# A change to a kernel

A Trainium2 kernel in Tile. Each change is traced through the code before it is run; then its result is given, and at the end why.

## The inputs

From the reference program:

~~~python
D_MODEL = 1024
BATCH = 1
SEQ = 2048
DEPTH = 1
GLA_WIDTH = D_MODEL // 2
DIFF_WIDTH = D_MODEL - GLA_WIDTH
GLA_HEADS = 4
GLA_DV = GLA_WIDTH // GLA_HEADS
GLA_DK = GLA_DV // 2
GLA_QK = GLA_HEADS * GLA_DK
GLA_GATE_RANK = 16
GLA_GATE_NORM = 16.0
GLA_CHUNK = 64
DIFF_HEADS = 4
DIFF_DV = DIFF_WIDTH // DIFF_HEADS
DIFF_DQK = DIFF_DV // 2
DIFF_QK = DIFF_HEADS * 2 * DIFF_DQK
Q_BLOCK = 128
ROPE_THETA = 10000.0
D_FF = 4 * D_MODEL
EPS = 1e-6
N_ADA = 6
PROJ_SIZES = (GLA_QK, GLA_QK, GLA_WIDTH, GLA_GATE_RANK, GLA_WIDTH, DIFF_QK, DIFF_QK, DIFF_WIDTH)
PROJ_WIDTH = sum(PROJ_SIZES)
kernel_name = "hybrid_gla_diffattn_parallel_block"
_drawn_inputs = setup_inputs
def setup_inputs(seed: int = 0) -> dict:
    key = jax.random.key(seed)
    ks = jax.random.split(key, 24)
    f32 = jnp.float32
    def nrm(k, shape, scale):
        return jax.random.normal(k, shape, f32) * scale
    def gain(k, shape):
        return 1.0 + 0.02 * jax.random.normal(k, shape, f32)
    offsets = jax.random.randint(ks[2], (BATCH, 1), 0, 1024, dtype=jnp.int32)
    positions = offsets + jnp.arange(SEQ, dtype=jnp.int32)[None, :]
    return {
        "x": nrm(ks[0], (BATCH, SEQ, D_MODEL), 1.0),
        "c": nrm(ks[1], (BATCH, D_MODEL), 1.0),
        "positions": positions,
        "ada_w": nrm(ks[3], (DEPTH, D_MODEL, N_ADA * D_MODEL), D_MODEL ** -0.5),
        "ada_b": nrm(ks[4], (DEPTH, N_ADA * D_MODEL), 0.02),
        "pre_norm_mix": gain(ks[5], (DEPTH, D_MODEL)),
        "post_norm_mix": gain(ks[6], (DEPTH, D_MODEL)),
        "w_in": nrm(ks[7], (DEPTH, D_MODEL, PROJ_WIDTH), D_MODEL ** -0.5),
        "gla_gate_w": nrm(ks[8], (DEPTH, GLA_GATE_RANK, GLA_QK), GLA_GATE_RANK ** -0.5),
        "gla_gate_b": nrm(ks[9], (DEPTH, GLA_QK), 0.1),
        "gla_norm": gain(ks[10], (DEPTH, GLA_DV)),
        "lambda_q1": nrm(ks[11], (DEPTH, DIFF_DQK), 0.1),
        "lambda_k1": nrm(ks[12], (DEPTH, DIFF_DQK), 0.1),
        "lambda_q2": nrm(ks[13], (DEPTH, DIFF_DQK), 0.1),
        "lambda_k2": nrm(ks[14], (DEPTH, DIFF_DQK), 0.1),
        "diff_norm": gain(ks[15], (DEPTH, DIFF_DV)),
        "w_out": nrm(ks[16], (DEPTH, D_MODEL, D_MODEL), D_MODEL ** -0.5),
        "pre_norm_mlp": gain(ks[17], (DEPTH, D_MODEL)),
        "post_norm_mlp": gain(ks[18], (DEPTH, D_MODEL)),
        "w_up": nrm(ks[19], (DEPTH, D_MODEL, D_FF), D_MODEL ** -0.5),
        "w_down": nrm(ks[20], (DEPTH, D_FF, D_MODEL), D_FF ** -0.5),
    }
def setup_inputs(seed=0):
    import zlib
    import numpy as np
    out = dict(_drawn_inputs(seed))
    spreads = {}
    factors = {'pre_norm_mix': 3.6,
     'post_norm_mix': 4.775,
     'gla_norm': 6.727,
     'lambda_k1': 4.77,
     'lambda_q2': 5.39,
     'lambda_k2': 7.916,
     'diff_norm': 8.0,
     'pre_norm_mlp': 5.91,
     'post_norm_mlp': 6.343}
    for name, (base, spread) in spreads.items():
        noise = np.random.default_rng([zlib.crc32(name.encode()), seed]).standard_normal(out[name].shape)
        drawn = base * np.exp(spread * noise) if base else spread * noise
        out[name] = __import__('jax').numpy.asarray(drawn.astype(out[name].dtype))
    for name, factor in factors.items():
        out[name] = (out[name] * factor).astype(out[name].dtype)
    return out
~~~

## The kernel

This version passes the check below. Parts that the changes do not touch are left out, as marked.

~~~python
import math
from contextlib import ExitStack
import concourse.bass as bass
import concourse.tile as tile
from concourse import mybir
from concourse.masks import make_identity
from concourse._compat import with_exitstack
F32 = mybir.dt.float32
F32R = mybir.dt.float32r
BF16 = mybir.dt.bfloat16
I32 = mybir.dt.int32
AF = mybir.ActivationFunctionType
ALU = mybir.AluOpType
AX = mybir.AxisListType
PSUM = bass.MemoryType.PSUM
DRAM = bass.MemoryType.DRAM
P = 128
S = 2048
D = 1024
NK = D // P
NH = 4
DFF = 4096
EPS = 1e-6
NT = S // 512
NTOK = S // P
LAM_INIT = 0.8 - 0.6 * math.exp(-0.3 * 0)
GNORM = 16.0
NEG = -3.0e38
HALVES = (64, 32, 16, 8, 4, 2, 1)
MIN_DECAY = 1.0e-17
# ... lines 31 to 33 left out
WL = 2
RA = 1.0
RB = 1.0
RC = 0.75
# ... lines 38 to 41 left out
MAGIC = 12582912.0
PI_LO = 3.1415925
@with_exitstack
def tile_hybrid_block(
    ctx, tc, x, c, pos, inv_freq, ada_w, ada_b, pre_mix, post_mix, w_in, w_lr,
    gate_w, gate_b, gla_norm, lams, diff_norm, w_out, pre_mlp, post_mlp, w_up, w_down, out,
):
    nc = tc.nc
    dram = ctx.enter_context(tc.tile_pool(name="dram", bufs=1, space=DRAM))
    const = ctx.enter_context(tc.tile_pool(name="const", bufs=1))
    kS = [dram.tile([4, P, S], F32, name=f"kS{h}") for h in range(2)]
    qS = [dram.tile([4, P, S], F32, name=f"qS{h}") for h in range(2)]
    vS = [dram.tile([P, NTOK, 2, P], F32, name=f"vS{q}") for q in range(2)]
    ropeS = [dram.tile([2, P, 512], F32, name=f"ropeS{t}") for t in range(NT)]
    gvS = [dram.tile([P, 4, 512], F32, name=f"gvS{t}") for t in range(NT)]
    sogS = [dram.tile([P, NH, 512], F32, name=f"sogS{t}") for t in range(NT)]
    mixS = [dram.tile([P, 4, 2 * NH, 2, P], F32, name=f"mixS{t}") for t in range(NT)]
    gtS = [dram.tile([1, D], F32, name=f"gtS{i}") for i in range(2)]
    xnS = [dram.tile([P, D], F32, name=f"xnS{i}") for i in range(NTOK)]
    x1S = [dram.tile([P, D], F32, name=f"x1S{i}") for i in range(NTOK)]
    ident = const.tile([P, P], F32, name="ident")
    make_identity(nc, ident)
    ones = const.tile([P, P], F32, name="ones")
    nc.vector.memset(ones, 1.0)
    tri = const.tile([P, P], F32, name="tri")
    nc.gpsimd.memset(tri, 1.0)
    nc.gpsimd.affine_select(out=tri, in_=tri, pattern=[[1, P]], compare_op=ALU.is_ge, fill=0.0,
                            base=0, channel_multiplier=-1)
    cst = const.tile([P, 4], F32, name="cst")
# ... lines 71 to 75 left out
    ccol = const.tile([P, NK], F32, name="ccol")
    nc.sync.dma_start(ccol, c)
    cols = const.tile([P, 48], F32, name="cols")
    prem = const.tile([P, 2, NK], F32, name="prem")
    postm = const.tile([P, 2, NK], F32, name="postm")
    gnc = const.tile([P, 2], F32, name="gnc")
    gbc = const.tile([P, 2], F32, name="gbc")
    ivf = const.tile([P, 1], F32, name="ivf")
    gw2 = const.tile([32, 2, P], F32, name="gw2")
    lamt = const.tile([P, 4, 64], F32, name="lamt")
    def load_consts():
        nc.sync.dma_start(cols, ada_b)
        nc.sync.dma_start(prem[:, 0, :], pre_mix)
        nc.sync.dma_start(prem[:, 1, :], pre_mlp)
        nc.sync.dma_start(postm[:, 0, :], post_mix)
        nc.sync.dma_start(postm[:, 1, :], post_mlp)
        nc.sync.dma_start(gnc[:, 0:1], gla_norm)
        nc.sync.dma_start(gnc[:, 1:2], diff_norm)
        nc.sync.dma_start(gbc, gate_b)
        nc.sync.dma_start(ivf, inv_freq)
        nc.sync.dma_start(gw2[0:16], gate_w)
        nc.sync.dma_start(gw2[16:32], gate_w)
        nc.sync.dma_start(lamt, lams.partition_broadcast(P))
    neglam = const.tile([P, 1], F32, name="neglam")
    ebt = const.tile([P, NT, 2, 4], F32, name="ebt")
    def rsqrt_col(pool, ss, n, inv_n, tag):
        y = pool.tile([P, n], F32, tag=tag + "y", name=tag + "y", bufs=2)
        nc.scalar.activation(y, ss, AF.Ln, scale=inv_n, bias=eps_c)
        nc.scalar.activation(y, y, AF.Exp, scale=-0.5)
        v = pool.tile([P, n], F32, tag=tag + "v", name=tag + "v", bufs=2)
        nc.vector.tensor_scalar(v, ss, inv_n, EPS, op0=ALU.mult, op1=ALU.add)
        w = pool.tile([P, n], F32, tag=tag + "w", name=tag + "w", bufs=2)
        nc.vector.tensor_tensor(w, y, y, op=ALU.mult)
        nc.vector.scalar_tensor_tensor(w, w, -0.5, v, op0=ALU.mult, op1=ALU.mult)
        r = pool.tile([P, n], F32, tag=tag + "r", name=tag + "r", bufs=2)
        nc.vector.scalar_tensor_tensor(r, w, 1.5, y, op0=ALU.add, op1=ALU.mult)
        return r
    def load_norm(src, xp, slots, on_act=False):
        xts = []
        ss = xp.tile([P, 4], F32, tag="nss", name="nss", bufs=2)
        for i in range(4):
            xt = xp.tile([P, D], F32, tag=slots[i][0], name="nx", bufs=slots[i][1])
            nc.sync.dma_start(xt, src[i])
            junk = xp.tile([P, D], BF16, tag="njunk", name="njunk", bufs=1)
            nc.scalar.activation(junk, xt, AF.Square, accum_out=ss[:, i:i + 1])
            xts.append(xt)
        r = rsqrt_col(xp, ss, 4, 1.0 / D, "nr")
        for i in range(4):
            if on_act:
                nc.scalar.activation(xts[i], xts[i], AF.Copy, scale=r[:, i:i + 1])
            else:
                nc.vector.tensor_scalar(xts[i], xts[i], r[:, i:i + 1], None, op0=ALU.mult)
        return xts
    def modulate(xts, a1, sh, hi, lo, tp, ttag, tb, pp, ptags):
        for k in range(NK):
            ps = pp.tile([P, 512], F32, tag=ptags[k % len(ptags)], name="ntr", bufs=2)
            for i in range(4):
                nc.tensor.transpose(ps[:, i * P:(i + 1) * P], xts[i][:, k * P:(k + 1) * P], ident)
            hf = tp.tile([P, 512], F32, tag=ttag, name="nhf", bufs=tb)
            nc.scalar.activation(hf, ps, AF.Identity, bias=sh[:, k:k + 1], scale=a1[:, k:k + 1])
            nc.vector.tensor_copy(hi[:, k, :], hf)
            eng = nc.gpsimd if k % 2 else nc.vector
            eng.tensor_tensor(lo[:, k, :], hf, hi[:, k, :].bitcast(F32), op=ALU.subtract)
    finished = set()
    def attention(tlist, sb, pw, pb, pp, tags, kb_, vb_, lag):
        steps = [(t, h, j) for t in tlist for h in range(NH) for j in range(4)]
        heads, qts, tiles, outs, rsd = {}, {}, {}, {}, {}
        dmask = sb.tile([P, 512], F32, tag="dmask", name="dmask", bufs=1)
        nc.gpsimd.memset(dmask, 0.0)
        nc.gpsimd.affine_select(out=dmask[:, 384:512], in_=dmask[:, 384:512], pattern=[[-1, P]],
                                compare_op=ALU.is_ge, fill=NEG, base=0, channel_multiplier=1)
        def rot_rows(src, h, n0, n):
            v = src[h // 2].rearrange("g (r m e) s -> (g r) m e s", m=2, e=2)
            return v[:, :, h % 2, n0:n0 + n]
        def load(step):
            t, h, j = step
            if (t, h) not in heads:
                Kc, Vc = [], []
                for ci in range(t + 1):
                    kt = sb.tile([P, 2, 512], F32R, tag="K", name="K", bufs=kb_)
                    nc.sync.dma_start(kt.bitcast(F32), rot_rows(kS, h, ci * 512, 512))
                    vt = sb.tile([P, 4, P], F32, tag="V", name="V", bufs=vb_)
# ... lines 158 to 161 left out
            if (t, h, j // 2) not in qts:
                q0 = 512 * t + 256 * (j // 2)
                qt = sb.tile([P, 2, 2, 256], F32R, tag="q", name="q", bufs=2)
# ... lines 165 to 169 left out
        def qk(step, ci):
            t, h, j = step
            Ps, nms, sums = tiles[step]
            Kc, qt = heads[t, h][0], qts[t, h, j // 2]
            qs = slice((j % 2) * P, (j % 2 + 1) * P)
            wd = 512 if ci < t else P * (j + 1)
            for m in range(2):
                ps = pp.tile([P, 512], F32, tag=tags["S"][0], name="S", bufs=tags["S"][1])
# ... lines 178 to 180 left out
                dst, nm = Ps[m][:, 512 * ci:512 * ci + wd], nms[m]
                init = None if ci == 0 else nm[:, ci - 1:ci]
                if ci < t:
                    nc.vector.tensor_scalar(dst, ps[:, :wd], -1.0, init, op0=ALU.mult, op1=ALU.min,
                                            accum_out=nm[:, ci:ci + 1])
                else:
                    nc.vector.tensor_tensor_reduce(out=dst, in0=ps[:, :wd], in1=dmask[:, 512 - wd:512],
                                                   op0=ALU.add, op1=ALU.min, scale=-1.0,
                                                   scalar=(3.0e38 if init is None else init),
                                                   accum_out=nm[:, ci:ci + 1])
        def softmax(step):
# ... lines 192 to 198 left out
            cf = sb.tile([P, 1], F32, tag="cf", name="cf", bufs=4)
# ... lines 200 to 202 left out
            if (t, h) not in rsd:
                rsd[t, h] = sb.tile([P, 4], F32, tag="rsd", name="rsd", bufs=3)
            nc.vector.tensor_copy(rsd[t, h][:, j:j + 1], sums[:, 1, 0:1])
        def pv(step, g):
            t, h, j = step
            pd, Vc = tiles[step][0][0], heads[t, h][1]
            if (t, h) not in outs:
                outs[t, h] = pp.tile([P, 4, P], F32, tag=tags["O"][0], name="O", bufs=tags["O"][1])
            nb = 4 * t + j + 1
            kbs = range(4 * g, min(4 * g + 4, nb))
            tp = pp.tile([P, 4, P], F32, tag=tags["T"][0], name="PT", bufs=tags["T"][1])
            for kb in kbs:
                nc.tensor.transpose(tp[:, kb % 4, :], pd[:, kb * P:(kb + 1) * P], ident)
            pt = sb.tile([P, 4, P], F32, tag="PTs", name="PTs", bufs=3)
# ... lines 217 to 220 left out
        def finish(t, h):
            finished.add((t, h))
            ops, rs1 = outs.pop((t, h)), rsd.pop((t, h))
            ss = sb.tile([P, 4], F32, tag="dss", name="dss", bufs=2)
            for j in range(4):
                junk = sb.tile([P, P], BF16, tag="djunk", name="djunk", bufs=1)
# ... lines 227 to 229 left out
            on = sb.tile([P, 4, P], F32, tag="don", name="don", bufs=1)
            nc.vector.tensor_tensor(on, ops, rr.unsqueeze(2).broadcast_to([P, 4, P]), op=ALU.mult)
            gps = pp.tile([P, 4, P], F32, tag=tags["T"][0], name="dps", bufs=tags["T"][1])
            for j in range(4):
                nc.tensor.transpose(gps[:, j, :], on[:, j, :], ident)
            mo = sb.tile([P, 4, 2, P], F32R, tag="dmo", name="dmo", bufs=1)
# ... lines 236 to 240 left out
        for s in range(n + lag):
            cur = steps[s] if s < n else None
            old = steps[s - lag] if s >= lag else None
            if cur is not None:
                for a in range(3):
                    load(steps[min(s + a, n - 1)])
                tiles[cur] = ([sb.tile([P, pw], F32, tag="P", name="P", bufs=pb) for _ in range(2)],
                              [sb.tile([P, 4], F32, tag="nm", name="nm", bufs=8) for _ in range(2)],
                              sb.tile([P, 2, 2], F32, tag="sums", name="sums", bufs=4))
# ... lines 250 to 263 left out
    c0 = ExitStack()
    cG = ExitStack()
    sb = c0.enter_context(tc.tile_pool(name="p0", bufs=2, side="left"))
    sg = cG.enter_context(tc.tile_pool(name="p0g", bufs=2, side="right"))
    cps = ExitStack()
    pp = cps.enter_context(tc.tile_pool(name="p0ps", bufs=1, space=PSUM))
    def ps_proj(name):
        return pp.tile([P, 512], F32, tag="A", name=name, bufs=2)
    def tA(name, dt=F32, shape=(P, 512)):
        return sb.tile(list(shape), dt, tag="tA", name=name, bufs=8)
    nc.scalar.preload_act_table_set("natural_log_exp_and_others")
    ca = const.tile([P, NK], F32, name="ca")
    nc.scalar.activation(ca, ccol, AF.Exp, scale=-1.0)
    nc.vector.tensor_scalar(ca, ca, 1.0, None, op0=ALU.add)
    nc.vector.reciprocal(ca, ca)
    nc.vector.tensor_tensor(ca, ca, ccol, op=ALU.mult)
    def rope_tables():
        angs = []
        for t in range(NT):
            pi = tA("posi", I32)
            nc.sync.dma_start(pi, pos[:, t * 512:(t + 1) * 512].partition_broadcast(P))
            ang = sg.tile([P, 512], F32, tag="nx", name="ang", bufs=4)
            nc.vector.tensor_copy(ang, pi)
            nc.vector.tensor_scalar(ang, ang, ivf, None, op0=ALU.mult)
            nn = tA("nn")
            nc.vector.tensor_scalar(nn, ang, 1.0 / (2 * math.pi), MAGIC, op0=ALU.mult, op1=ALU.add)
            nc.vector.tensor_scalar(nn, nn, -MAGIC, None, op0=ALU.add)
            for cc in (TWO_PI_1, TWO_PI_2, TWO_PI_3):
                nc.vector.scalar_tensor_tensor(ang, nn, -cc, ang, op0=ALU.mult, op1=ALU.add)
            nc.vector.tensor_scalar(ang, ang, PI_LO, -PI_LO, op0=ALU.min, op1=ALU.max)
            angs.append(ang)
            yield
        for t in range(NT):
            sn = sb.tile([P, 512], F32, tag="sinT", name="sn", bufs=2)
            tc.keep_in_program_order(nc.scalar.activation(sn, angs[t], AF.Sin))
            cn = sb.tile([P, 512], F32, tag="cosT", name="cn", bufs=2)
            tc.keep_in_program_order(nc.scalar.activation(cn, angs[t], AF.Abs))
            tc.keep_in_program_order(nc.scalar.activation(cn, cn, AF.Sin, scale=-1.0, bias=hpi_c))
            nc.gpsimd.dma_start(ropeS[t][0], cn)
            nc.gpsimd.dma_start(ropeS[t][1], sn)
        tc.keep_in_program_order(nc.scalar.preload_act_table_set("natural_log_exp_and_others"))
    def ada_chunk(j, acc=None):
        if acc is None:
            acc = sb.tile([P, D], F32, tag="adacc", name="adacc", bufs=1)
        for k in range(NK):
            raw = sb.tile([P, D], F32, tag="wraw", name="adaraw", bufs=3)
            nc.sync.dma_start(raw, ada_w[k * P:(k + 1) * P, j * D:(j + 1) * D])
            if k == 0:
                nc.vector.tensor_scalar(acc, raw, ca[:, 0:1], None, op0=ALU.mult)
            else:
                nc.vector.scalar_tensor_tensor(acc, raw, ca[:, k:k + 1], acc, op0=ALU.mult, op1=ALU.add)
            yield
        return acc
    def ada_cols(j, acc=None):
        acc = yield from ada_chunk(j, acc)
        ps = ps_proj("adaps")
        for b in range(NK):
            nc.tensor.matmul(ps[:, b:b + 1], acc[:, b * P:(b + 1) * P], ones[:, 0:1], start=True, stop=True)
        nc.vector.tensor_tensor(cols[:, j * NK:(j + 1) * NK], cols[:, j * NK:(j + 1) * NK], ps[:, 0:NK], op=ALU.add)
    def ada_gate(j, g):
        yield from ada_cols(j)
        gc = tA("gcol", F32, (P, NK))
        nc.vector.tensor_tensor(gc, cols[:, j * NK:(j + 1) * NK], postm[:, g, :], op=ALU.mult)
        yield
        ps = ps_proj("gtps")
        nc.tensor.transpose(ps[0:NK, 0:P], gc, ident)
        gr = tA("grow", F32, (NK, P))
        nc.vector.tensor_copy(gr, ps[0:NK, 0:P])
        nc.gpsimd.dma_start(gtS[g].rearrange("o (k p) -> (o k) p", p=P), gr)
    def make_a1(i, j):
        nc.vector.scalar_tensor_tensor(prem[:, i, :], cols[:, j * NK:(j + 1) * NK], 1.0, prem[:, i, :],
                                       op0=ALU.add, op1=ALU.mult)
    def ada_rest():
        yield from ada_gate(2, 0)
        yield from ada_cols(4)
        yield from ada_cols(3)
        make_a1(1, 4)
        yield from ada_gate(5, 1)
    def run(g, n=None):
        while n is None or n > 0:
            if next(g, run) is run:
                return False
            n = None if n is None else n - 1
        return True
    hT = {}
    NX = ([("nx", 4)] * 4, [("gin", 2), ("gin", 2), ("onm", 1), ("mo", 1)])
    def load_x(t):
        return load_norm([x[t * 512 + i * P:t * 512 + (i + 1) * P, :] for i in range(4)], sg, NX[t % 2], t == 0)
    def norm_in(t, xts=None, ptags="C"):
        hi = sb.tile([P, NK, 512], F32R, tag="hThi", name="hThi", bufs=2)
        lo = sb.tile([P, NK, 512], F32R, tag="hTlo", name="hTlo", bufs=2)
        xts = xts or load_x(t)
        modulate(xts, prem[:, 0, :], cols[:, 0:NK], hi, lo, sb, "tA", 8, pp, ptags)
        hT[t] = (hi, lo)
    def split_w(p, pool, nb, eng=nc.vector):
        whi, wlo = [], []
        for hf in range(2):
            raw = pool.tile([P, 4, 256], F32, tag="wraw", name="wraw", bufs=nb)
            nc.sync.dma_start(raw, w_in[p, :, 4 * hf:4 * hf + 4, :])
            wh = pool.tile([P, 4, 256], F32R, tag="whi", name="whi", bufs=nb)
            wl = pool.tile([P, 4, 256], F32R, tag="wlo", name="wlo", bufs=nb)
            nc.scalar.copy(wh, raw)
            eng.tensor_tensor(wl, raw, wh.bitcast(F32), op=ALU.subtract)
            whi += [wh[:, k, :] for k in range(4)]
            wlo += [wl[:, k, :] for k in range(4)]
        return whi, wlo
    sc_a = ada_cols(1)
    run(sc_a, 3)
    load_consts()
    run(sc_a)
    make_a1(0, 1)
    sh_a = ada_cols(0, sb.tile([P, 4, 256], F32, tag="whi", name="adacc", bufs=3).rearrange("p a b -> p (a b)"))
    run(sh_a, 3)
    xts = load_x(0)
    run(sh_a)
    norm_in(0, xts, "CBDCBDCB")
    def gla_consts(pool, lraw):
        nc.sync.dma_start(lraw, w_lr)
        lw1 = pool.tile([P, NK, 32], F32R, tag="lw1", name="lw1", bufs=1)
        lw2 = pool.tile([P, NK, 32], F32R, tag="lw2", name="lw2", bufs=1)
        nc.vector.memset(lw2.bitcast(F32), 0.0)
        nc.vector.tensor_copy(lw1[:, :, 0:16], lraw)
        nc.vector.tensor_copy(lw2[:, :, 0:16], lraw)
        nc.vector.tensor_tensor(lw1[:, :, 16:32], lraw, lw1[:, :, 0:16].bitcast(F32), op=ALU.subtract)
        rst = pool.tile([P, 512], F32, tag="rst", name="rst", bufs=1)
        nc.vector.memset(rst, 1.0)
        nc.vector.memset(rst.rearrange("p (c n) -> p c n", n=P)[:, :, 0:1], 0.0)
        states = []
        for i in range(2):
            st = pool.tile([P, 2, 2, P], F32, tag=f"state{i}", name=f"state{i}", bufs=1)
            nc.vector.memset(st, 0.0)
            states.append(st)
        return lw1, lw2, rst, states
    glac = gla_consts(sg, sb.tile([P, NK, 16], F32, tag="wraw", name="lraw", bufs=3))
    lam_p = tA("lam_p", F32, (P, 2, 64))
    nc.vector.tensor_tensor(lam_p[:, 0, :], lamt[:, 0, :], lamt[:, 1, :], op=ALU.mult)
    nc.vector.tensor_tensor(lam_p[:, 1, :], lamt[:, 2, :], lamt[:, 3, :], op=ALU.mult)
    lam_s = sb.tile([P, 2], F32, tag="lam_s", name="lam_s", bufs=1)
    nc.vector.tensor_reduce(lam_s, lam_p, axis=AX.X, op=ALU.add)
    nc.scalar.activation(lam_s, lam_s, AF.Exp)
    nc.vector.tensor_tensor(neglam, lam_s[:, 1:2], lam_s[:, 0:1], op=ALU.subtract)
    nc.vector.tensor_scalar(neglam, neglam, -LAM_INIT, None, op0=ALU.add)
    nc.vector.tensor_scalar(gnc[:, 1:2], gnc[:, 1:2], 1.0 - LAM_INIT, None, op0=ALU.mult)
    rest, rope = ada_rest(), rope_tables()
    def load_w(p):
        if p != 2 and p != 3:
            run(rest, 2)
        return split_w(p, sb, 3)
    def proj_t(w, cb, t):
        ps = ps_proj("projt")
        whi, wlo = w
        hi, lo = hT[t]
        cs = slice(cb * P, (cb + 1) * P)
        for k in range(NK):
            nc.tensor.matmul(ps, whi[k][:, cs], hi[:, k, :], start=(k == 0), stop=False)
            nc.tensor.matmul(ps, whi[k][:, cs], lo[:, k, :], start=False, stop=False)
            nc.tensor.matmul(ps, wlo[k][:, cs], hi[:, k, :], start=False, stop=(k == NK - 1))
        return ps
    def proj_n(w, t, i2):
        ps = ps_proj("projn")
        whi, wlo = w
        hi, lo = hT[t]
        for i in range(2):
            o = ps[:, i * 256:(i + 1) * 256]
            tk = slice((2 * i2 + i) * P, (2 * i2 + i + 1) * P)
            for k in range(NK):
                nc.tensor.matmul(o, hi[:, k, tk], whi[k], start=(k == 0), stop=False)
                nc.tensor.matmul(o, hi[:, k, tk], wlo[k], start=False, stop=False)
                nc.tensor.matmul(o, lo[:, k, tk], whi[k], start=False, stop=(k == NK - 1))
        return ps
    def gate_scan(t, consts, pool, ta):
        hi, lo = hT[t]
        lw1, lw2, rst = consts[0:3]
        ps = ps_proj("lrps")
        for k in range(NK):
            nc.tensor.matmul(ps[0:32, :], lw1[:, k, :], hi[:, k, :], start=(k == 0), stop=False)
            nc.tensor.matmul(ps[0:32, :], lw2[:, k, :], lo[:, k, :], start=False, stop=(k == NK - 1))
        lrT = pool.tile([32, 512], F32, tag="lrT", name="lrT", bufs=1)
        nc.vector.tensor_copy(lrT, ps[0:32, :])
        for j in range(2):
            zp = ps_proj("zps")
            nc.tensor.matmul(zp, gw2[:, j, :], lrT, start=True, stop=True)
            za, zm, b16 = ta("za"), ta("zm"), ta("b16")
            nc.scalar.activation(za, zp, AF.Abs, bias=gbc[:, j:j + 1])
            nc.vector.tensor_scalar(zm, zp, gbc[:, j:j + 1], 0.0, op0=ALU.add, op1=ALU.min)
            nc.scalar.activation(za, za, AF.Exp, scale=-1.0)
            nc.scalar.activation(za, za, AF.Ln, bias=one_c)
            nc.vector.tensor_tensor(zm, zm, za, op=ALU.subtract)
            nc.vector.tensor_tensor_scan(b16, rst, zm, 0.0, op0=ALU.mult, op1=ALU.add)
            yield j, b16
    E, Ei = {}, {}
    def gates(t):
        for j, b16 in gate_scan(t, glac, sg, tA):
            nc.vector.tensor_scalar(b16, b16, MIN_LOG16, None, op0=ALU.max)
            e1 = sg.tile([P, 512], F32, tag="qd", name="qd", bufs=4)
            e2 = sg.tile([P, 512], F32, tag="kd", name="kd", bufs=4)
            nc.scalar.activation(e1, b16, AF.Exp, scale=1.0 / GNORM)
            nc.scalar.activation(e2, b16, AF.Exp, scale=-1.0 / GNORM)
            nc.vector.tensor_copy(ebt[:, t, j, :], e1.rearrange("p (c n) -> p c n", n=P)[:, :, P - 1])
            E[t, j], Ei[t, j] = e1, e2
    def gla_proj(ts2):
        for q in range(2):
            w = load_w(2 + q)
            run(rope, 1)
            for t in ts2:
                if q == 0 and t % 2:
                    norm_in(t)
                    gates(t)
                for i2 in range(2):
                    ps = proj_n(w, t, i2)
                    ev = tA("gvev", F32, (P, 2, 256))
                    nc.scalar.copy(ev.rearrange("p a b -> p (a b)"), ps)
                    nc.gpsimd.dma_start(gvS[t][:, 2 * i2:2 * i2 + 2, 256 * q:256 * q + 256], ev)
        for q in range(2):
            w = load_w(4 + q)
            run(rope, 1)
            for j in range(2):
                for t in ts2:
                    ps = proj_t(w, j, t)
                    ev = tA("ogev")
                    nc.scalar.activation(ev, ps, AF.Exp, scale=-1.0)
                    nc.scalar.activation(ev, ev, AF.Ln, bias=one_c)
                    nc.scalar.activation(ev, ev, AF.Exp, scale=-1.0)
                    nc.vector.tensor_tensor(ev, ps, ev, op=ALU.mult)
                    nc.gpsimd.dma_start(sogS[t][:, 2 * q + j, :], ev)
        run(rope)
        w = load_w(0)
        for j in range(2):
# ... lines 492 to 499 left out
    def gla_in(ck, pool, nb):
        t, ci = ck // 4, ck % 4
        gin = pool.tile([P, 2, 512], F32, tag="gin", name="gin", bufs=nb)
        gv, sog = gin[:, 0, :], gin[:, 1, :].rearrange("p (h n) -> p h n", h=NH)
        nc.sync.dma_start(gv, gvS[t][:, ci, :])
        nc.sync.dma_start(sog, sogS[t][:, :, ci * P:(ci + 1) * P])
        return gv, sog
    def gla_mix(qd, kdT, AT, gv, state, tag):
        ops = pp.tile([P, NH, P], F32, tag=tag, name="ops", bufs=2)
        for j in range(2):
            for hh in range(2):
                nc.tensor.matmul(ops[:, 2 * j + hh, :], qd[j], state[:, j, hh, :], start=True, stop=False)
                nc.tensor.matmul(ops[:, 2 * j + hh, :], AT[:, j, hh, :],
                                 gv[:, (2 * j + hh) * P:(2 * j + hh + 1) * P], start=False, stop=True)
        ups = pp.tile([P, 2, 2, P], F32, tag="C", name="ups", bufs=2)
        for j in range(2):
            nc.tensor.matmul(ups[:, j, :, :], kdT[:, j * P:(j + 1) * P], gv[:, 256 * j:256 * j + 256],
                             start=True, stop=True)
        return ops, ups
    def gla_norm_out(ops, pool):
        ss = pool.tile([P, NH], F32, tag="gss", name="gss", bufs=2)
        for h in range(NH):
            junk = pool.tile([P, P], BF16, tag="gjunk", name="gjunk", bufs=1)
            nc.scalar.activation(junk, ops[:, h, :], AF.Square, accum_out=ss[:, h:h + 1])
        rr = rsqrt_col(pool, ss, NH, 1.0 / P, "gr")
        onm = pool.tile([P, 2, NH, P], F32, tag="onm", name="onm", bufs=1)
        on = onm[:, 0, :, :]
        nc.vector.tensor_tensor(on, ops, rr.unsqueeze(2).broadcast_to([P, NH, P]), op=ALU.mult)
        return onm
    def gla_store(ck, onm, sog, pool):
        on, mf = onm[:, 0, :, :], onm[:, 1, :, :]
        gps = pp.tile([P, NH, P], F32, tag="C", name="gps", bufs=2)
        for h in range(NH):
            nc.tensor.transpose(gps[:, h, :], on[:, h, :], ident)
        nc.vector.scalar_tensor_tensor(mf, gps, gnc[:, 0:1], sog, op0=ALU.mult, op1=ALU.mult)
        mo = pool.tile([P, NH, 2, P], F32R, tag="mo", name="mo", bufs=1)
        nc.vector.tensor_copy(mo[:, :, 0, :], mf)
        nc.vector.tensor_tensor(mo[:, :, 1, :], mf, mo[:, :, 0, :].bitcast(F32), op=ALU.subtract)
        nc.gpsimd.dma_start(mixS[ck // 4][:, ck % 4, 0:NH, :, :], mo.bitcast(F32))
    def gla(ts2):
        states = glac[3]
        for ck in range(4 * ts2[0], 4 * ts2[0] + 8):
# ... lines 542 to 544 left out
            tps = pp.tile([P, 256], F32, tag="C", name="tps", bufs=2)
            for j in range(2):
                nc.tensor.transpose(tps[:, j * P:(j + 1) * P], Ei[t, j][:, cs], ident)
            kdT = sg.tile([P, 256], F32, tag="kdT", name="kdT", bufs=2)
            nc.scalar.copy(kdT, tps)
            AT = sg.tile([P, 2, 2, P], F32, tag="AT", name="AT", bufs=2)
            for hh in range(2):
                sps = pp.tile([P, 2, P], F32, tag="B", name="sps", bufs=2)
# ... lines 553 to 568 left out
    def gla_any(tq, gn, gcon, masks):
        def ta(name):
            return gn.tile([P, 512], F32, tag=name, name=name, bufs=2)
        hi = gn.tile([P, NK, 512], F32R, name="hThi")
        lo = gn.tile([P, NK, 512], F32R, name="hTlo")
        xts = load_norm([x[tq * 512 + i * P:tq * 512 + (i + 1) * P, :] for i in range(4)], gn, [("nx", 4)] * 4)
        modulate(xts, prem[:, 0, :], cols[:, 0:NK], hi, lo, gn, "nhf", 2, pp, "C")
        hT[tq] = (hi, lo)
        b16s = [b for _, b in gate_scan(tq, gcon, gn, ta)]
        qr, kr = [], []
        for p, dst, sc in ((0, qr, 0.125), (1, kr, 1.0)):
            w = split_w(p, gn, 2)
            for j in range(2):
                d = gn.tile([P, 512], F32, tag=f"raw{p}{j}", name="raw")
# ... lines 583 to 585 left out
        for ck in range(4 * tq, 4 * tq + 4):
            cs = slice((ck % 4) * P, (ck % 4 + 1) * P)
            gv, sog = gla_in(ck, gn, 1)
            AT = gn.tile([P, 2, 2, P], F32, tag="AT", name="AT")
            kdT = gn.tile([P, 256], F32, tag="kdT", name="kdT")
            tps = pp.tile([P, 256], F32, tag="C", name="tps", bufs=2)
            qd, eb = [], []
            for j in range(2):
                b = b16s[j][:, cs]
                def scores(qq, kk, mask, first):
                    for hh in range(2):
                        r = slice(64 * hh, 64 * hh + 64)
                        sps = pp.tile([P, P], F32, tag="B", name="sps", bufs=2)
                        nc.tensor.matmul(sps, kk[r], qq[r], start=True, stop=True)
                        if first:
                            nc.vector.tensor_tensor(AT[:, j, hh, :], sps, mask, op=ALU.mult)
                        else:
                            tm = gn.tile([P, P], F32, tag="tm", name="tm", bufs=2)
                            nc.vector.tensor_tensor(tm, sps, mask, op=ALU.mult)
                            nc.vector.tensor_tensor(AT[:, j, hh, :], AT[:, j, hh, :], tm, op=ALU.add)
                scores(qr[j][:, cs], kr[j][:, cs], ident, True)
                for i, h in enumerate(HALVES):
                    e = gn.tile([P, P // (2 * h), 2 * h], F32, tag="e", name="e", bufs=2)
# ... lines 609 to 614 left out
                    qe = gn.tile([P, P], F32, tag="qe", name="qe", bufs=2)
                    ke = gn.tile([P, P], F32, tag="ke", name="ke", bufs=2)
# ... lines 617 to 619 left out
                d = gn.tile([P, P], F32, tag="e", name="d", bufs=2)
# ... lines 621 to 624 left out
                q_ = gn.tile([P, P], F32, tag=f"qdec{j}", name="qdec")
                nc.scalar.activation(q_, b, AF.Exp, scale=1.0 / GNORM)
                b_ = gn.tile([P, 1], F32, tag=f"ebc{j}", name="ebc")
# ... lines 628 to 636 left out
            for hh in range(2):
                r = slice(64 * hh, 64 * hh + 64)
                nc.vector.tensor_tensor(ns[r, :, hh, :], ns[r, :, hh, :], ups[r, :, hh, :], op=ALU.add)
            gla_store(ck, gla_norm_out(ops, gn), sog, gn)
    def diff_proj(ts2):
        cosT, sinT = {}, {}
        for t in ts2:
            cosT[t] = sb.tile([P, 512], F32, tag="cosT", name="cosT", bufs=2)
            sinT[t] = sb.tile([P, 512], F32, tag="sinT", name="sinT", bufs=2)
            nc.sync.dma_start(cosT[t], ropeS[t][0])
            nc.sync.dma_start(sinT[t], ropeS[t][1])
        for p in range(4):
            w = load_w(6 + p)
            dst = qS if p < 2 else kS
            scale = 0.125 if p < 2 else 1.0
            for t in ts2:
                fab = []
                for cb in range(2):
                    ps = proj_t(w, cb, t)
                    f = tA("rf")
                    nc.scalar.activation(f, ps, AF.Copy, scale=scale)
                    fab.append(f)
                    if cb == 0:
                        yield
                fa, fb = fab
                r1, r2, r3 = tA("r1"), tA("r2"), tA("r3")
                nc.gpsimd.tensor_tensor(r2, fb, sinT[t], op=ALU.mult)
                nc.gpsimd.tensor_tensor(r3, fb, cosT[t], op=ALU.mult)
                nc.vector.tensor_tensor(r1, fa, cosT[t], op=ALU.mult)
                nc.vector.tensor_tensor(r1, r1, r2, op=ALU.subtract)
                nc.vector.tensor_tensor(fa, fa, sinT[t], op=ALU.mult)
                nc.vector.tensor_tensor(fb, fa, r3, op=ALU.add)
                for g, src in ((0, r1), (1, fb)):
                    hi = sb.tile([P, 512], F32R, tag="rhi", name="rhi", bufs=2)
                    lo = sb.tile([P, 512], F32R, tag="rlo", name="rlo", bufs=2)
                    nc.vector.tensor_copy(hi, src)
                    nc.vector.tensor_tensor(lo, src, hi.bitcast(F32), op=ALU.subtract)
                    tk = slice(t * 512, (t + 1) * 512)
                    nc.gpsimd.dma_start(dst[p % 2][g, :, tk], hi.bitcast(F32))
                    nc.gpsimd.dma_start(dst[p % 2][2 + g, :, tk], lo.bitcast(F32))
                yield
        for q in range(2):
            w = load_w(10 + q)
            for t in ts2:
                for i2 in range(2):
                    ps = proj_n(w, t, i2)
                    ev = tA("vev", F32, (P, 2, 256))
                    nc.scalar.copy(ev.rearrange("p a b -> p (a b)"), ps)
                    b0 = 4 * t + 2 * i2
                    nc.gpsimd.dma_start(vS[q][:, b0:b0 + 2, :, :], ev.rearrange("p a (e d) -> p a e d", e=2))
                    yield
    gates(0)
    gla_proj((0, 1))
    dp, ga = diff_proj((0, 1)), gla((0, 1))
    for i in range(22):
        run(ga, 1 + (i + GA0 >= 22))
        run(dp, 1)
    norm_in(2)
    run(dp, 1)
    gates(2)
    run(dp)
    run(ga)
    gla_proj((2, 3))
    dp, ga = diff_proj((2, 3)), gla((2, 3))
    while run(ga, GA1):
        run(dp, 1)
    cG.close()
    fm = const.tile([P, 1], F32, name="fm")
    nc.vector.tensor_reduce(fm, ebt.rearrange("p a b c -> p (a b c)"), axis=AX.X, op=ALU.min)
    nc.vector.tensor_scalar(fm, fm, MIN_DECAY, None, op0=ALU.is_lt)
    fps = pp.tile([P, 512], F32, tag="A", name="fps", bufs=2)
    nc.tensor.matmul(fps[0:1, 0:1], fm, ones[:, 0:1], start=True, stop=True)
    fi = const.tile([1, 1], I32, name="fi")
    nc.vector.tensor_copy(fi, fps[0:1, 0:1])
    cA = ExitStack()
    sa = cA.enter_context(tc.tile_pool(name="pA0", bufs=2, side="right", reuse_waits="tile"))
    atags = {"S": ("B", 2), "O": ("D", 2), "T": ("C", 2)}
    at = attention((0, 1), sa, 1024, 6, pp, atags, 3, 3, 2)
    while run(dp, 1):
        run(at, AT0)
    run(rest)
    c0.close()
    with tc.tile_pool(name="gc", bufs=1, side="left", reuse_waits="tile") as gc:
        flag = nc.values_load(fi[0:1, 0:1], min_val=0, max_val=P)
        with tc.If(flag > 0):
            gcon = gla_consts(gc, gc.tile([P, NK, 16], F32, name="lraw"))
            masks = gc.tile([P, len(HALVES), P], F32, name="masks")
            nc.vector.memset(masks, 1.0)
            for i, h in enumerate(HALVES):
                mv = masks[:, i, :].rearrange("p (a c) -> p a c", c=2 * h)
                nc.vector.memset(mv[:, :, 0:h], 0.0)
                nc.gpsimd.affine_select(out=mv, in_=mv, pattern=[[-2 * h, P // (2 * h)], [0, 2 * h]],
                                        compare_op=ALU.is_ge, fill=0.0, base=0, channel_multiplier=1)
                nc.gpsimd.affine_select(out=mv, in_=mv, pattern=[[2 * h, P // (2 * h)], [0, 2 * h]],
                                        compare_op=ALU.is_ge, fill=0.0, base=h - 1, channel_multiplier=-1)
            for t in range(NT):
                gla_any(t, gc, gcon, masks)
    c1 = ExitStack()
    sw = c1.enter_context(tc.tile_pool(name="p1w", bufs=2, side="left", reuse_waits="tile"))
    gtg = sw.tile([P, D], F32, tag="gtg", name="gtg", bufs=1)
    nc.gpsimd.dma_start(gtg, gtS[0].partition_broadcast(P))
    wohi, wolo = [], []
    for k in range(NK):
        run(at, WL)
        raw = sw.tile([P, D], F32, tag="wx", name="woraw", bufs=3)
        nc.gpsimd.dma_start(raw, w_out[k * P:(k + 1) * P, :])
        wh = sw.tile([P, D], F32R, tag=f"wohi{k}", name="wohi", bufs=1)
        wl = sw.tile([P, D], F32R, tag=f"wolo{k}", name="wolo", bufs=1)
        nc.scalar.copy(wh, raw)
        nc.vector.tensor_tensor(wl, raw, wh.bitcast(F32), op=ALU.subtract)
        wohi.append(wh)
        wolo.append(wl)
    def out_proj(tiles):
        for tk in tiles:
            assert all((tk // 4, h) in finished for h in range(NH))
            mx = sw.tile([P, 2 * NH, 2, P], F32R, tag="mx", name="mx", bufs=2)
            for ks in (slice(0, 7), slice(7, 8)) if tk >= 12 else (slice(0, 8),):
                nc.sync.dma_start(mx[:, ks].bitcast(F32), mixS[tk // 4][:, tk % 4, ks])
            xt = sw.tile([P, D], F32, tag="wx", name="wxt", bufs=3)
            nc.sync.dma_start(xt, x[tk * P:(tk + 1) * P, :])
            yps = []
            ss = sw.tile([P, 2], F32, tag="wss", name="wss", bufs=2)
            for b in range(2):
                yp = pp.tile([P, 512], F32, tag=("B" if tk > 12 and tk % 2 else "A"), name="Y", bufs=2)
# ... lines 761 to 767 left out
                junk = sw.tile([P, 512], BF16, tag="wjunk", name="wjunk", bufs=1)
                nc.scalar.activation(junk, yp, AF.Square, accum_out=ss[:, b:b + 1])
                yps.append(yp)
            s1 = sw.tile([P, 1], F32, tag="ws1", name="ws1", bufs=2)
            nc.vector.tensor_tensor(s1, ss[:, 0:1], ss[:, 1:2], op=ALU.add)
            r = rsqrt_col(sw, s1, 1, 1.0 / D, "wr")
            yt = sw.tile([P, D], F32, tag="wx", name="wyt", bufs=3)
# ... lines 775 to 779 left out
            s2 = sw.tile([P, 1], F32, tag="ws2", name="ws2", bufs=2)
# ... lines 781 to 785 left out
    def interleave(at, first, rate, later):
        due, i = 0.0, 0
        while run(at, 1):
            due += rate if i < first else later
            while due >= 1.0:
                if len(wsteps) == 96 or not ready(len(wsteps) // 8):
                    due = 0.0
                    break
                run(op, 1)
                wsteps.append(1)
                due -= 1.0
            i += 1
    wsteps = []
    def ready(tk):
        return all((tk // 4, h) in finished for h in range(NH))
# ... lines 801 to 803 left out
    sa = cA.enter_context(tc.tile_pool(name="pA1", bufs=2, side="right", reuse_waits="tile"))
# ... lines 805 to 809 left out
    sh = c2.enter_context(tc.tile_pool(name="p2h", bufs=2, side="right", reuse_waits="tile"))
    FC = 2
    def norm_mid(half, pp, ptags):
        out_ = []
        for t in range(2):
            hi = sh.tile([P, NK, 512], F32R, tag=f"h2hi{t}", name="h2hi", bufs=1)
            lo = sh.tile([P, NK, 512], F32R, tag=f"h2lo{t}", name="h2lo", bufs=1)
            tk0 = 8 * half + 4 * t
            xts = []
            for i in range(4):
                xt = sh.tile([P, D], F32, tag="mraw", name="nx", bufs=4)
# ... lines 821 to 824 left out
        return out_
    def split(raw, hi, lo):
        nc.scalar.copy(hi, raw)
        nc.vector.tensor_tensor(lo, raw, hi.bitcast(F32), op=ALU.subtract)
    def up_w(ff):
        raw = sh.tile([P, NK, P], F32, tag="mraw", name="upraw", bufs=4)
        nc.sync.dma_start(raw, w_up[ff])
        whi = sh.tile([P, NK, P], F32R, tag="uphi", name="uphi", bufs=2)
        wlo = sh.tile([P, NK, P], F32R, tag="uplo", name="uplo", bufs=2)
        split(raw, whi, wlo)
        return whi, wlo
# ... lines 836 to 842 left out
    pp = c2.enter_context(tc.tile_pool(name="p2ps", bufs=1, space=PSUM, reuse_waits="tile"))
    sm = c2.enter_context(tc.tile_pool(name="p2m", bufs=2, side="left", reuse_waits="tile"))
    gtg = sm.tile([P, D], F32, tag="gtg", name="gtg", bufs=1)
    nc.sync.dma_start(gtg, gtS[1].partition_broadcast(P))
    def up(w):
        whi, wlo = w
        ut = []
        for t in range(2):
            ps = pp.tile([P, 512], F32, tag="up", name="up", bufs=2)
# ... lines 852 to 856 left out
            r = sh.tile([P, 512], F32, tag="nhf", name="relu", bufs=3)
            nc.scalar.activation(r, ps, AF.Relu)
            nc.vector.tensor_tensor(r, r, r, op=ALU.mult)
            uhi = sm.tile([P, 512], F32R, tag="uhi", name="uhi", bufs=6)
            ulo = sm.tile([P, 512], F32R, tag="ulo", name="ulo", bufs=6)
# ... lines 862 to 864 left out
    def down_w(ff):
        raw = sh.tile([P, D], F32, tag="mraw", name="dnraw", bufs=4)
        nc.sync.dma_start(raw, w_down[ff * P:(ff + 1) * P, :])
        dhi = sm.tile([P, D], F32R, tag="dnhi", name="dnhi", bufs=4)
        dlo = sm.tile([P, D], F32R, tag="dnlo", name="dnlo", bufs=4)
        split(raw, dhi, dlo)
        return dhi, dlo
    def load_x1(ti, half):
        xt = (sh if half else sm).tile([P, D], F32, tag="mraw" if half else "fx", name="x1t", bufs=4 if half else 2)
        nc.sync.dma_start(xt, x1S[ti])
        return xt
    def final(ti, ya, xts):
        half = ti // 8
        xt = xts.pop(ti) if ti in xts else load_x1(ti, half)
        ss = sm.tile([P, 2], F32, tag="fss", name="fss", bufs=2)
        for b in range(2):
            junk = sm.tile([P, 512], BF16, tag="fjunk", name="fjunk", bufs=1)
            nc.scalar.activation(junk, ya[:, 512 * b:512 * b + 512], AF.Square, accum_out=ss[:, b:b + 1])
        s1 = sm.tile([P, 1], F32, tag="fs1", name="fs1", bufs=2)
# ... lines 884 to 896 left out
    xts, downw = {}, {}
    for half in range(2):
        yacc = [sm.tile([P, D], F32, tag=f"yacc{i}", name="yacc", bufs=1) for i in range(8)]
        for fc in range(32 // FC):
# ... lines 901 to 913 left out
            for i in range(8):
                tk = slice((i % 4) * P, (i % 4) * P + P)
                for b in range(2):
                    cs = slice(512 * b, 512 * b + 512)
                    ps = pp.tile([P, 512], F32, tag="dn", name="dn", bufs=4)
# ... lines 919 to 931 left out
_INV_FREQ = [
# ... lines 933 to 955 left out
    def rot(a):
        return a.reshape(D, 2, 2, 2, 2, 32).transpose(0, 1, 4, 5, 3, 2).reshape(D, 512)
# ... lines 958 to 971 left out
_INS = ["x", "c", "pos", "inv_freq", "ada_w", "ada_b", "pre_mix", "post_mix", "w_in", "w_lr", "gate_w",
        "gate_b", "gla_norm", "lams", "diff_norm", "w_out", "pre_mlp", "post_mlp", "w_up", "w_down"]
_OUTS = [((2048, 1024), "float32")]
def kernel(**inputs):
# ... lines 976 to 983 left out
    for name in _INS:
        a = laid[name]
        arrays[f"in_{name}_dram"] = a
        args.append(nc.dram_tensor(f"in_{name}_dram", a.shape, _mybir.dt.from_np(a.dtype), kind="ExternalInput").ap())
    for i, (shape, dtype) in enumerate(_OUTS):
        dt = _mybir.dt.from_np(_np.dtype(dtype))
        args.append(nc.dram_tensor(f"out_{i}_dram", shape, dt, kind="ExternalOutput").ap())
# ... lines 991 to 996 left out
~~~

## The check

Each version is built for the chip and then run in the instruction-level simulator with its race detector on. The run must end, and the outputs must be finite and agree with the reference within bounds. A version can fail by a data race, a semaphore race, a deadlock, NaN or inf, wrong values, a read of memory that it has not written, or a refusal by the build. The simulator fills memory that was never written with NaN and refuses most reads of bytes that still belong to an earlier tile. Tile gives a tile its slot at its first write; tiles of one tag take their slots in the order in which the code first writes them, while other ready work may be reordered; a deadlock over slots is found when the kernel is built.

## Change 1, to the kernel above

~~~diff
--- before.py
+++ after.py
@@ -126,8 +126,8 @@
             else:
                 nc.vector.tensor_scalar(xts[i], xts[i], r[:, i:i + 1], None, op0=ALU.mult)
         return xts
-    def modulate(xts, a1, sh, hi, lo, tp, ttag, tb, pp, ptags):
-        for k in range(NK):
+    def modulate(xts, a1, sh, hi, lo, tp, ttag, tb, pp, ptags, ks=range(NK)):
+        for k in ks:
             ps = pp.tile([P, 512], F32, tag=ptags[k % len(ptags)], name="ntr", bufs=2)
             for i in range(4):
                 nc.tensor.transpose(ps[:, i * P:(i + 1) * P], xts[i][:, k * P:(k + 1) * P], ident)
@@ -330,9 +330,26 @@
         gr = tA("grow", F32, (NK, P))
         nc.vector.tensor_copy(gr, ps[0:NK, 0:P])
         nc.gpsimd.dma_start(gtS[g].rearrange("o (k p) -> (o k) p", p=P), gr)
-    def make_a1(i, j):
-        nc.vector.scalar_tensor_tensor(prem[:, i, :], cols[:, j * NK:(j + 1) * NK], 1.0, prem[:, i, :],
+    def make_a1(i, j, c0=0, c1=NK):
+        nc.vector.scalar_tensor_tensor(prem[:, i, c0:c1], cols[:, j * NK + c0:j * NK + c1], 1.0, prem[:, i, c0:c1],
                                        op0=ALU.add, op1=ALU.mult)
+    def ada_half(j, hf):
+        acc = tA("adah")
+        for a in range(4):
+            raw = sb.tile([P, 2, 512], F32, tag="wraw", name="adaraw", bufs=3)
+            c0 = j * D + hf * 512
+            nc.sync.dma_start(raw, ada_w[2 * a * P:2 * (a + 1) * P, c0:c0 + 512].rearrange("(r p) n -> p r n", p=P))
+            for r in range(2):
+                k = 2 * a + r
+                if k == 0:
+                    nc.vector.tensor_scalar(acc, raw[:, r, :], ca[:, 0:1], None, op0=ALU.mult)
+                else:
+                    nc.vector.scalar_tensor_tensor(acc, raw[:, r, :], ca[:, k:k + 1], acc, op0=ALU.mult, op1=ALU.add)
+        ps = ps_proj("adaps")
+        for b in range(4):
+            nc.tensor.matmul(ps[:, b:b + 1], acc[:, b * P:(b + 1) * P], ones[:, 0:1], start=True, stop=True)
+        cs = slice(j * NK + 4 * hf, j * NK + 4 * hf + 4)
+        nc.vector.tensor_tensor(cols[:, cs], cols[:, cs], ps[:, 0:4], op=ALU.add)
     def ada_rest():
         yield from ada_gate(2, 0)
         yield from ada_cols(4)
@@ -352,9 +369,11 @@
     def norm_in(t, xts=None, ptags="C"):
         hi = sb.tile([P, NK, 512], F32R, tag="hThi", name="hThi", bufs=2)
         lo = sb.tile([P, NK, 512], F32R, tag="hTlo", name="hTlo", bufs=2)
+        hT[t] = (hi, lo)
         xts = xts or load_x(t)
-        modulate(xts, prem[:, 0, :], cols[:, 0:NK], hi, lo, sb, "tA", 8, pp, ptags)
-        hT[t] = (hi, lo)
+        for ks in (range(4), range(4, NK)):
+            modulate(xts, prem[:, 0, :], cols[:, 0:NK], hi, lo, sb, "tA", 8, pp, ptags, ks)
+            yield
     def split_w(p, pool, nb, eng=nc.vector):
         whi, wlo = [], []
         for hf in range(2):
@@ -367,16 +386,17 @@
             whi += [wh[:, k, :] for k in range(4)]
             wlo += [wl[:, k, :] for k in range(4)]
         return whi, wlo
-    sc_a = ada_cols(1)
-    run(sc_a, 3)
+    ada_half(1, 0)
     load_consts()
-    run(sc_a)
-    make_a1(0, 1)
-    sh_a = ada_cols(0, sb.tile([P, 4, 256], F32, tag="whi", name="adacc", bufs=3).rearrange("p a b -> p (a b)"))
-    run(sh_a, 3)
     xts = load_x(0)
-    run(sh_a)
-    norm_in(0, xts, "CBDCBDCB")
+    n0 = norm_in(0, xts, "CBDCBDCB")
+    ada_half(0, 0)
+    make_a1(0, 1, 0, 4)
+    run(n0, 1)
+    ada_half(1, 1)
+    ada_half(0, 1)
+    make_a1(0, 1, 4, NK)
+    run(n0)
     def gla_consts(pool, lraw):
         nc.sync.dma_start(lraw, w_lr)
         lw1 = pool.tile([P, NK, 32], F32R, tag="lw1", name="lw1", bufs=1)
@@ -467,7 +487,7 @@
             run(rope, 1)
             for t in ts2:
                 if q == 0 and t % 2:
-                    norm_in(t)
+                    run(norm_in(t))
                     gates(t)
                 for i2 in range(2):
                     ps = proj_n(w, t, i2)
@@ -691,7 +711,7 @@
     for i in range(22):
         run(ga, 1 + (i + GA0 >= 22))
         run(dp, 1)
-    norm_in(2)
+    run(norm_in(2))
     run(dp, 1)
     gates(2)
     run(dp)
~~~

### Trace

1. The diff, hunk by hunk.
 - `modulate` gains `ks=range(NK)` and loops over it.
 - `make_a1` gains `c0, c1`, which limit the columns of `prem` and `cols`.
 - New `ada_half(j, hf)`: tag `tA` accumulator, tag `wraw` raw tile [P, 2, 512], PSUM tag `A`, and a read-modify-write of four columns of `cols`.
 - `norm_in` becomes a generator with two yields; `hT[t]` is set at its head.
 - Start-up: `ada_cols(1)` and `ada_cols(0, ...)` give way to four `ada_half` calls. `ada_half(1, 0)` stands before `load_consts()`, and the borrowed `whi` accumulator goes away.
 - `gla_proj` and the main sequence wrap `norm_in` in `run(...)`.

2. `modulate` with `ks`. The first call has k = 0..3, the second k = 4..7. The PSUM tag is `ptags[k % len(ptags)]`. With "CBDCBDCB", k = 0..7 gives C, B, D, C, B, D, C, B, as before. With "C", every k gives C. `hi[:, k, :]` and `lo[:, k, :]` are written once per k, and the union is 0..7, so all eight slices are covered once both halves run.

3. Does every caller drain the generator? For t = 0, `run(n0, 1)` calls `next` once: it creates `hi` and `lo`, runs k = 0..3 and stops at the first yield. `run(n0)` then runs k = 4..7 and exhausts it. In `gla_proj`, `run(norm_in(t))` drains for t = 1 and 3. `run(norm_in(2))` drains before `gates(2)`. `gates(0)` follows `run(n0)`. No bare `norm_in(...)` call remains in the printed lines, so `hT` is filled before each printed consumer.

4. `ada_half` shapes. `ada_w[2*a*P:2*(a+1)*P, c0:c0+512]` has 256 rows. `"(r p) n -> p r n"` with p = 128 gives [128, 2, 512], with row block r = 0 at k = 2a and r = 1 at k = 2a + 1. For a = 3 the rows are 768..1023 and k = 6, 7. The SBUF side has partitions as dim 0, so later dims step inside the row. Its size is 2*512*4 = 4096 bytes, equal to the old `wraw` [P, D]. The accumulator of 2048 bytes equals the largest of the other `tA` tiles. Space does not grow.

5. Column indices. For j = 1, hf = 0: `c0` = 1024 and `cs` = 8..11. For j = 1, hf = 1: `c0` = 1536 and `cs` = 12..15. For j = 0: `cs` = 0..3, then 4..7. The matmul takes `acc[:, b*P:(b+1)*P]` for b = 0..3 within 512 columns. Each `ps[:, b:b+1]` is a complete start/stop group of its own, and `ps[:, 0:4]` is read by VectorE only where written. The second start clears written bits and not data, as the Trainium skill's PSUM page states, so the earlier columns keep their results. The add takes one PSUM input and one SBUF input, which is legal.

6. Slots. The `wraw` tag has 3 buffers, each raw tile being consumed by two VectorE operations before a later raw tile takes its slot. The `tA` tag has 8 slots: one `adah` is live at a time, plus short-lived `nhf` tiles. `ada_half` yields nowhere, so in the code's order no other `tA` user stands between an accumulator's first write and its last read. No cycle over slots arises here.

7. Who writes `cols` before each read? `cols = const.tile([P, 48], F32, name="cols")` allocates only. The first writer in the old code is `nc.sync.dma_start(cols, ada_b)` inside `load_consts()`. Old order: `run(sc_a, 3)` issued three raw loads and three accumulations, then `load_consts()`, then `run(sc_a)` reached the final add into `cols`. New order: `ada_half(1, 0)` is an ordinary function, so it runs in full first, ending with `nc.vector.tensor_tensor(cols[:, cs], cols[:, cs], ps[:, 0:4], op=ALU.add)` at `cs` = 8..11. Only afterwards comes `load_consts()`.

8. Could anything else write columns 8..11 of `cols` earlier? The `load_consts` definition is not a call. Lines 71 to 75 are left out, but they stand before `cols` is created, so they cannot write it. Between its creation and `ada_half(1, 0)` the only tile that the printed start-up code writes, definitions aside, is `ca`. `ca` comes from `ccol`, loaded by its own DMA earlier, so that operand is sound.

9. Could scheduling move the DMA of `ada_b` ahead of the add? The add is traced first, reading and writing `cols[:, 8:12]`; the DMA writes all 48 columns later in program order. Tile records a write-after-read and write-after-write dependency, which holds the DMA behind the add. The add therefore reads bytes in `cols` that nothing has written, on every schedule.

10. What follows if that read were let through? The sum would be NaN in columns 8..11, and then the DMA of `ada_b` would overwrite them. `make_a1(0, 1, 0, 4)` would read bias alone, without the product of `silu(c)` and `ada_w`. The projection has a scale of about D**-0.5 times the norm of ca, so the scale of the first 512 channels would be materially wrong. That would be finite and wrong, but it comes later than the unwritten read.

11. The other halves. `ada_half(0, 0)`, `ada_half(1, 1)` and `ada_half(0, 1)` all follow `load_consts()`, so their adds start from `ada_b`. `make_a1(0, 1, 0, 4)` reads `prem[:, 0, 0:4]`, loaded by then. The k = 0..3 pass reads `cols[:, 0:4]` and `prem[:, 0, 0:4]` only, and these precede it. `make_a1(0, 1, 4, NK)` updates columns 4..7 once, so nothing is multiplied twice. These close.

12. Weighing. Generator handling, halving indices, shapes and slots hold. The one fault is the add into `cols[:, 8:12]` before its first write, certain on every schedule and met within the first instructions. The lost projection (wrong values) ranks behind it, and the NaN itself is overwritten before it could reach an output. The forecast is a refused read of never-written memory.

Verdict before the run: it reads memory that it has not written, or goes out of bounds (chance of passing: 2 in 100).

### Result

The version read memory that it had not written, or went out of bounds.

~~~text
RuntimeError: Attempt to read data for sbuf tensor cols_133 (id: 11) accessed memory that's uninitialized
~~~

## Trying a fix

Steps 7 and 9 found this fault. The uninitialized `cols_133` is the `cols` tile, whose columns 8 to 11 `ada_half(1, 0)` reads before `load_consts()`. A repair must put the load of `ada_b` before that add; swapping the two calls does so and keeps all four halves.

~~~diff
--- before.py
+++ after.py
@@ -387,6 +387,6 @@
             wlo += [wl[:, k, :] for k in range(4)]
         return whi, wlo
+    load_consts()
     ada_half(1, 0)
-    load_consts()
     xts = load_x(0)
     n0 = norm_in(0, xts, "CBDCBDCB")
~~~

`nc.sync.dma_start(cols, ada_b)` now precedes every read of `cols`, so all four adds start from the bias and no later load overwrites a sum. The swap allocates nothing and changes no slot order, since `load_consts` writes only tiles of `const`. What remains is a second fault hidden behind the early stop, in the split `norm_in` or the halved indices; steps 2 to 6 and 11 hold there, so a pass is likely. Chance of passing: 93 in 100.

The patched version passed the check.

The pass confirms that loading `ada_b` before the first add cures the fault, and that the split `norm_in` and the halved indices hold no second fault that this check finds; the patched version was not run on a chip. The swap keeps all four halves but gives up one ordering: the constant loads now precede the first `ada_w` loads on `nc.sync`. Calling `load_consts()` inside the first half, just before its final add, would keep that order; that variant was not run.

## Why change 1 failed

The deciding rule is that a VectorE read of a tile needs an earlier write in the code's order; the code and the message give it. Before the change, the generator protected these lines: `run(sc_a, 3)` stopped short of the final add, which ran in `run(sc_a)`, after the load.

A chip would be harmed too, by the code's order (not run): the DMA would overwrite the sum with `ada_b`, and `make_a1(0, 1, 0, 4)` would use the bias alone.

The trace in hindsight. The forecast was right. Step 7 decided it, by following `ada_half(1, 0)` to its last line; steps 8 and 9 closed an earlier writer and a reordered DMA.

Step 6 is false where it says "one `adah` is live at a time": nothing orders the first write in `ada_half(0, 0)` behind the end of `ada_half(1, 0)`, and with 8 `tA` slots two may be live. This does not harm the slot finding, which the pass of the patched version bears out.

Step 10's lost product is a second effect of the same order, and the repair removes it too. The message settles that the read is refused at once. Step 8 closed lines 71 to 75 by their position, but did not name the other omitted lines between the creation of `cols` and `ada_half(1, 0)`, such as 250 to 263; the message shows that none of them had written all the bytes that the add reads.

To carry over. When a generator that was advanced a few steps around a load call becomes a plain function, check that each read of a loaded tile in it still comes after the call that fills the tile, and that no later load overwrites what it wrote there.
